# A change to a kernel

A Trainium2 kernel in raw Bass. Each change is traced through the code before it is run; then its result is given, and at the end why.

## The inputs

From the reference program:

~~~python
D_MODEL = 1024
BATCH = 1
SEQ = 512
DEPTH = 2
DEC_BATCH = 1
DEC_SEQ = 32
PAST_LEN = 256
CHUNK = 64
NORM_EPS = 1e-6
A_HEADS = 4
A_DK = 128
A_DV = 128
A_W = A_HEADS * A_DV
A_COLS = 4 * A_W + 2 * A_HEADS
FORGET_BIAS_LO = 3.0
FORGET_BIAS_HI = 6.0
B_HEADS = 8
B_KV = 2
B_GROUP = B_HEADS // B_KV
B_HD = 64
B_W = B_HEADS * B_HD
B_COLS = B_W + 2 * B_KV * B_HD
WINDOW = 128
WIN_CHUNKS = WINDOW // CHUNK
NUM_BUCKETS = 32
REL_MAX_DIST = 256
C_HEADS = 8
C_HD = 64
C_W = C_HEADS * C_HD
C_DECAY_LORA = 64
C_AAA_LORA = 64
C_GATE_LORA = 128
C_COLS = 3 * C_W + C_DECAY_LORA + C_AAA_LORA + C_GATE_LORA
GN_EPS = 64e-5
N_BRANCH = 3
IN_COLS = A_COLS + B_COLS + C_COLS + N_BRANCH * D_MODEL
D_FF = -(-8 * D_MODEL // (3 * 256)) * 256
kernel_name = 'hybrid_streaming_encoder_step'
~~~

The reference program's inputs, by name, type and shape:

~~~text
x_prompt: float32 [1, 512, 1024]
x_sample: float32 [1, 32, 1024]
cache_swa_k: float32 [2, 1, 128, 2, 64]
cache_swa_v: float32 [2, 1, 128, 2, 64]
state_mlstm_c: float32 [2, 1, 4, 128, 128]
state_mlstm_n: float32 [2, 1, 4, 128]
state_mlstm_m: float32 [2, 1, 4]
state_rwkv_s: float32 [2, 1, 8, 64, 64]
state_rwkv_shift: float32 [2, 1, 1, 1792]
w_in: float32 [2, 1024, 7688]
norm_mix_pre: float32 [2, 1024]
norm_mix_post: float32 [2, 1024]
norm_ffn_pre: float32 [2, 1024]
norm_ffn_post: float32 [2, 1024]
a_gate_bias: float32 [2, 8]
a_norm: float32 [2, 512]
rel_bias: float32 [32, 8]
b_sinks: float32 [2, 8]
c_mu: float32 [2, 1792]
c_w0: float32 [2, 512]
c_w_w2: float32 [2, 64, 512]
c_a0: float32 [2, 512]
c_w_a2: float32 [2, 64, 512]
c_w_g2: float32 [2, 128, 512]
c_k_k: float32 [2, 512]
c_k_a: float32 [2, 512]
c_r_k: float32 [2, 512]
c_gn_g: float32 [2, 512]
c_gn_b: float32 [2, 512]
w_branch_a: float32 [2, 512, 1024]
w_branch_b: float32 [2, 512, 1024]
w_branch_c: float32 [2, 512, 1024]
w_out: float32 [2, 1024, 1024]
w_ffn_in: float32 [2, 1024, 5632]
w_ffn_out: float32 [2, 2816, 1024]
~~~

## The kernel

This version passes the check below. Parts that the changes do not touch are left out, as marked.

~~~python
import math
from contextlib import ExitStack
import numpy as np
import concourse.bass as bass
from concourse import mybir
P = 128
D = 1024
TP, TS = 512, 32
T = TP + TS
DEPTH = 2
KD = D // P
A_H, A_W = 4, 512
# ... lines 13 to 17 left out
CT = C_COLS // P
# ... lines 19 to 28 left out
CW = TP + 1 + TS
# ... lines 30 to 44 left out
def shape_constants():
    c = {}
    c["ident"] = np.eye(P)
    c["ones"] = np.ones((P, P))
    c["headones"] = np.kron(np.eye(2), np.ones((64, 64)))
    s = np.arange(64)[:, None]
    t = np.arange(64)[None, :]
    both = lambda m: np.tile(m.astype(np.float64), (2, 1))
    c["lt_le"] = np.concatenate([both(s < t), both(s <= t)], axis=1)
# ... lines 54 to 56 left out
        level.append(both(same & (s % (2 * b) >= b) & (t % (2 * b) < b)))
    c["levels"] = np.concatenate(level, axis=1)
    c["level0_up"] = both((s // 2 == t // 2) & (s % 2 == 0) & (t % 2 == 1))
    c["level0_neg"] = -both((s // 2 == t // 2) & (s % 2 == 1) & (t % 2 == 0))
    c["eye64"] = both(s == t)
    a = np.arange(P)
    c["future_neg"] = np.where(a[:, None] > a[None, :], -1e30, 0.0)
# ... lines 64 to 72 stand in the diff
    c["sel"] = sel
    m = np.ones((P, T))
    m[:, 0:TP:P] = 0
    m[:, TP] = 0
    c["scan_rows"] = m
    rel = np.arange(256) - 63 - WINDOW
    half, exact = 16, 8
    n = np.abs(rel)
    far = exact + (np.log(np.maximum(n, 1).astype(np.float32) / np.float32(exact)) / math.log(256 / exact)
                   * (half - exact)).astype(np.int32)
    bucket = np.where(rel > 0, half, 0) + np.where(n < exact, n, np.minimum(far, half - 1))
    hot = np.zeros((P, 256))
    hot[np.clip(bucket, 0, 31), np.arange(256)] = 1
    c["bucket_hot"] = hot
    v = np.zeros((P, 8))
# ... lines 88 to 92 left out
    at, cols, parts = {}, 0, []
    for k, x in c.items():
        at[k] = (cols, x.shape[1])
        cols += x.shape[1]
        parts.append(x)
    return at, np.concatenate(parts, axis=1).astype(np.float32)
class Count:
    def __init__(self, sem):
        self.sem, self.value, self.seen = sem, 0, {}
# ... lines 102 to 123 left out
        self.empty = {r: Count(sem(f"{name}_emptied_by_{r}")) for r in ("act", "dve")}
        self.last = None
# ... lines 126 to 131 left out
        self.last = reader
# ... lines 133 to 142 left out
    out, used, at = [], 0, 0.0
# ... lines 144 to 193 left out
def view(ap, free, start=0):
    return bass.AP(tensor=ap.tensor, offset=ap.offset + start, ap=[list(ap.ap[0])] + [list(x) for x in free])
def build(nc, a, o):
# ... lines 197 to 207 left out
        at = base[0]
# ... lines 209 to 211 left out
    def place(name, shape, at, dt=F32):
        n = 4 * int(np.prod(shape[1:]))
        assert at + n <= limit, (name, at + n, limit)
        return nc.alloc_sbuf_tensor_at(name, shape, dt, offset=at)
    def fixed(name, shape, dt=F32):
        return place(name, shape, region(4 * int(np.prod(shape[1:]))), dt)
# ... lines 218 to 232 left out
    x = place("x", [P, KD, T], x_at)
    xnh_at = region(2 * 4 * KD * T)
    xh = place("xn_high", [P, KD, T], xnh_at, F32R)
    xl = place("xn_low", [P, KD, T], xnh_at + 4 * KD * T, F32R)
# ... lines 237 to 244 left out
    cc = place("c_cols", [P, CT, CW], cc_at)
    craw = place("c_raw", [P, 2, CW + 1], craw_at)
    acols = place("a_cols", [P, 16, T], acols_at)
    AK, AV, AO, AQ = 0, 4, 8, 12
    def worker(start):
        at = [start]
        def w(name, shape, dt=F32):
            t = place(name, shape, at[0], dt)
            at[0] += (4 * int(np.prod(shape[1:])) + 31) // 32 * 32
            return t
        w.end = lambda: at[0]
        return w
    w = worker(x_at)
# ... lines 258 to 262 left out
    merged = place("merged", [P, KD, T], x_at)
    w = worker(craw_at)
    decay_log, in_rate, kk, scratch, kprime, cum = (w(n, [P, 512]) for n in (
        "c_decay_log", "c_in_rate", "c_kk", "c_scratch", "c_kprime", "c_cum"))
    kap_r = w("c_kappa_r", [P, 4, 2, P])
    tanh_w = w("c_tanh_w", [64, P])
    vt, kt, bt = (w(n, [P, 512]) for n in ("c_v_tokens", "c_k_tokens", "c_b_tokens"))
    a_rb_at = w.end()
    a_rb = w("c_a_rb", [P, 8, 2, 64])
# ... lines 272 to 284 stand in the diff
    vb = w("b_values_odd", [P, 4, P])
    vcache = w("b_v_cache", [P, P])
    kout = w("b_k_out", [P, 2, P])
    assert w.end() <= acols_at + 4 * AQ * T
    w = worker(rest)
    gate_t = w("gate_tanh", [P, 2, T])
    prod = w("gate_product", [P, 2, T])
    assert w.end() <= acols_at + 4 * AQ * T
    w = worker(craw_at)
    y_dev = w("c_y_deviation", [P, 4, CW])
    y_rn = w("c_y_rsqrt", [P, 4, CW])
    y_sq = w("c_y_squares", [P, 2, CW])
    assert w.end() <= a_rb_at
    gate_c = place("gate_tanh_c", [P, KD, T], a_rb_at)
    assert a_rb_at + 4 * KD * T <= bh_at
    w = worker(a_work)
    r_li, r_m, r_g, r_in, r_nm, r_wk = (w(n, [P, T]) for n in ("a_li", "a_m", "a_g", "a_inter", "a_negm", "a_wk"))
    a_den = w("a_den", [P, 4, T])
    r_lf, r_f = a_den[:, 0, :], a_den[:, 1, :]
    dexp, qt, kw = (w(n, [P, 512]) for n in ("a_dexp", "a_q_inter", "a_k_weighted"))
    vo = w("a_values_ones", [P, 4, 256])
    cn = w("a_state", [P, 4, 256])
    a_cols_t = w("a_cols_tokens", [P, 8])
    a_dec = w("a_decay", [P, 4])
    m_prev = w("a_m_prev", [P, 8])
    g_last = w("a_g_last", [P, 8])
    ncol = w("a_n_col", [P, 4])
    assert w.end() <= acols_at
    squares = place("squares", [P, KD, T], acols_at)
    mixed = place("mixed", [P, KD, T], acols_at + 4 * KD * T)
    rstd = place("rstd", [P, T], a_work)
    w = worker(arena)
# ... lines 317 to 320 left out
    ffn_y = place("ffn_y", [P, KD, T], xnh_at)
    sq2 = place("squares_ffn", [P, KD, T], xnh_at + 4 * KD * T)
    w = worker(arena)
# ... lines 324 to 327 left out
    y_tok = place("y_tokens", [P, 5, D], arena)
    ctx = ExitStack()
    with ctx:
        gp = ctx.enter_context(nc.psum_tensor("psum_products", [P, 4, 512], F32))
        mp = [ctx.enter_context(nc.psum_tensor(f"psum_mixer{i}", [P, 512], F32)) for i in range(4)]
# ... lines 333 to 338 left out
        def C(name, lo=0, n=None):
            at, width = const_at[name]
            return cst[:, at + lo:at + (width if n is None else lo + n)]
        bank = [Bank(f"bank{i}", mp[i], sem) for i in range(4)]
# ... lines 343 to 353 left out
        def flow(name):
            if name not in flows:
                flows[name] = count(name)
            return flows[name]
# ... lines 358 to 377 left out
        def unit_parts(s):
            kind, l = s[0], s[1]
            def cols(src, c0, n=P, m0=0, rows=None):
                v = src[l] if rows is None else src[l, rows[0]:rows[1]]
                nk = v.shape[0] // P
                return ((slice(0, P), slice(0, nk), slice(m0, m0 + n)),
# ... lines 384 to 396 left out
            if kind == "branch":
                c0 = s[3] * P
                if s[2] == 1:
                    v = a["w_branch_b"][l].rearrange("(v m d) n -> v d m n", v=2, d=64)
                    return [((slice(64 * i, 64 * i + 64), slice(0, 4), slice(0, P)), v[i, :, :, c0:c0 + P])
# ... lines 402 to 424 left out
        def gv(t, n):
            return t[:, 0:4 * n].rearrange("p (f n) -> p f n", n=n)
# ... lines 427 to 431 left out
        def _(pe):
            def mm(out, lhsT, rhs, start=True, stop=True):
                return pe.matmul(out, lhsT, rhs, start=start, stop=stop, skip_group_check=True)
            def order_after(ins):
                chains["pe"].inc(ins)
                pe.wait_ge(chains["pe"].sem, chains["pe"].value)
# ... lines 438 to 533 left out
            def c_prep(l, g):
# ... lines 535 to 547 left out
                for f in range(4):
                    last = mm(mp[1][:, f * n:(f + 1) * n], lora[64:128, f * P:(f + 1) * P], cc[64:128, 12, at:at + n])
                bank[1].filled(last, "act", ("c_la", l, g))
                bank[0].claim(pe)
                for f in range(4):
                    last = pe.transpose(mp[0][0:n, f * P:(f + 1) * P], cc[:, 8 + f, at:at + n], C("ident"))
# ... lines 554 to 557 left out
            def c_scaled(l, g):
# ... lines 559 to 562 left out
                bank[3].filled(mm(mp[3][:, 0:4 * n], C("headones"), scratch[:, 0:4 * n]), "dve")
                flow("c_scaled").wait_next(pe, "pe")
                for b, src in ((1, kprime), (2, in_rate)):
                    bank[b].claim(pe)
                    for f in range(4):
                        last = pe.transpose(mp[b][0:n, f * P:(f + 1) * P], gv(src, n)[:, f, :], C("ident"))
                    bank[b].filled(last, "act")
            def heads():
                for p in range(4):
                    for q in range(2):
                        yield 2 * p + q, p, q
            def c_gram(l, g):
                n, at, nch, L = c_group(g)
                def grams(banks, src, q):
                    for p in range(4):
                        h = 2 * p + q
                        for c in range(nch):
                            out = mp[banks[h // 4]][64 * c:64 * c + L, (h % 4) * 2 * L:(h % 4 + 1) * 2 * L]
                            last = mm(out.rearrange("p (u t) -> p u t", u=2),
                                      gv(src, n)[64 * q:64 * q + 64, p, c * L:c * L + L],
                                      kap_r[64 * q:64 * q + 64, p, :, c * L:c * L + L])
# ... lines 584 to 589 left out
                for q in range(2):
                    for p in range(4):
                        for c in range(nch):
                            last = mm(mp[1][64 * c:64 * c + L, (2 * p + q) * L:(2 * p + q + 1) * L],
                                      kap_r[64 * q:64 * q + 64, p, 0, c * L:c * L + L],
                                      gv(in_rate, n)[64 * q:64 * q + 64, p, c * L:c * L + L])
                    if q == 0:
                        order_after(last)
# ... lines 598 to 607 left out
                order_after(ends[-1][1])
# ... lines 609 to 613 left out
            def c_level(l, g, k):
                n, at, nch, L = c_group(g)
                def by_head(b, lhsT, rhs, mark=None):
                    bank[b].claim(pe)
                    for h in range(8):
                        last = mm(mp[b][0:n, h * L:(h + 1) * L], lhsT[0:n, h, 0:n], rhs[0:n, h, 0:L])
# ... lines 620 to 634 left out
            def c_chain(l, g, c):
                n, at, nch, L = c_group(g)
                if g == 4:
                    pe.wait_ge(flow("c_state_in").sem, 16 * (l + 1))
                    bank[0].claim(pe)
                    for h, p, q in heads():
                        last = mm(mp[0][64 * q:64 * q + 64, p * 64:(p + 1) * 64], s_nat[64 * q:64 * q + 64, p, :],
                                  C("ident")[64 * q:64 * q + 64, 64 * q:64 * q + 64])
                    bank[0].filled(last, "dve")
                r = slice(64 * c, 64 * c + L)
                cur = (2 * g + c) % 2
                bank[0].claim(pe)
                for h in range(8):
                    last = mm(mp[0][r, h * 64:(h + 1) * 64], b_rk[r, h, 0, 0:L], vt[r, h * 64:(h + 1) * 64],
# ... lines 649 to 666 stand in the diff
                for h in range(8):
# ... lines 668 to 685 stand in the diff
                flow("c_state").wait_next(pe, "pe")
# ... lines 687 to 693 stand in the diff
                for b in range(2):
                    bank[first + b].claim(pe)
                    c0, c1 = (0, Y_CUT) if b == 0 else (Y_CUT, CW)
                    bank[first + b].filled(mm(mp[first + b][:, 0:c1 - c0], weights, src[:, c0:c1]), reader, mark)
            def c_variance(l, f):
                if f == 0:
                    bank[3].wait_emptied(pe, ("c_state", l, 4))
                over_sequence(0, C("headones"), cc[:, f, :], "dve")
# ... lines 702 to 704 left out
            def c_finish(l, f):
                if f == 0:
                    flow("c_gate_in").wait_next(pe, "pe")
                over_sequence(2 * (f % 2), lora[:, 512 + f * P:512 + (f + 1) * P], cc[:, 13, :], "dve")
                fill(2)
            def a_chunk(l, g):
# ... lines 711 to 715 left out
                for h in range(4):
                    last = mm(mp[0][0:n, h * n:(h + 1) * n], sel(h, n), r_g[0:4, at:at + n])
                bank[0].filled(last, "dve", ("a_g", l, g))
                bank[1].claim(pe)
                for h in range(4):
                    last = mm(mp[1][:, h * n:(h + 1) * n], sel(h, P), r_in[0:4, at:at + n])
                bank[1].filled(last, "dve")
                bank[2].claim(pe)
                mm(mp[2][0:n, 0:4], r_li[0:4, at:at + n], C("ident")[0:4, 0:4])
                bank[2].filled(mm(mp[2][0:n, 4:8], r_wk[0:4, at:at + n], C("ident")[0:4, 0:4]), "act")
                bank[3].claim(pe)
                for h in range(4):
                    last = mm(mp[3][0:n, h * n:(h + 1) * n], acols[:, AK + h, at:at + n], acols[:, AQ + h, at:at + n])
# ... lines 729 to 736 left out
            def a_chunk_out(l, g):
# ... lines 738 to 740 left out
                for h in range(4):
                    last = mm(mp[0][:, h * n:(h + 1) * n], sel(h, P), r_nm[0:4, at:at + n])
# ... lines 743 to 747 left out
                for b, c0, mark in ((3, P, ("a_den", l, g)), (2, 0, None)):
                    bank[b].claim(pe)
                    for h in range(4):
                        out = mp[b][:, h * n:(h + 1) * n]
                        mm(out, vo[0:n, h, c0:c0 + P], dexp[0:n, h * n:(h + 1) * n], stop=False)
                        last = mm(out, cn[:, h, c0:c0 + P], qt[:, h * n:(h + 1) * n], start=False)
                    bank[b].filled(last, "act", mark)
                for b in range(2):
# ... lines 756 to 758 left out
                    for i in range(2):
                        h = 2 * b + i
                        last = mm(mp[1 + b][:, i * 256:(i + 1) * 256], kw[0:n, h * P:(h + 1) * P], vo[0:n, h, :])
                    bank[1 + b].filled(last, "dve", ("a_state", l, g))
            def a_finish(l):
                for h in range(4):
                    fill(2)
                    flow("a_h_sq").wait_next(pe, "pe")
                    for b in range(2):
                        bk = 2 * (h % 2) + b
                        bank[bk].claim(pe)
                        bank[bk].filled(mm(mp[bk][:, 0:HALF], C("ones"), (r_li, r_wk)[h % 2][:, b * HALF:(b + 1) * HALF]),
# ... lines 771 to 897 left out
        def _(act):
            step = Lane(act, chains["act"])
            def fn(out, in_, f, **kw_):
                return act.activation(out, in_, f, **kw_)
            def split_high(n):
# ... lines 903 to 910 left out
                high_ready.inc(fn(wh[:, n % NSPLIT, 0:nk], wraw[:, unit_no[s] % NRAW, 0:nk], ACT.Copy))
# ... lines 912 to 914 left out
            def load_x():
                for k in range(1, KD, 2):
                    bank[3].read(act, "act")
                    step(fn(x[:, k, 0:TP], mp[3][:], ACT.Copy), bank[3].empty["act"])
                bank[0].read(act, "act")
                step(fn(x[:, :, TP:T], mp[0][:, 0:KD * TS].rearrange("p (k n) -> p k n", n=TS), ACT.Copy), bank[0].empty["act"])
                bank[0].read(act, "act")
                step(fn(prm[:, :, :], mp[0][:, 0:DEPTH * P].rearrange("p (l n) -> p l n", n=P)[:, :, 0:NPARAM], ACT.Copy),
# ... lines 923 to 940 left out
            def norm_pre(l, w_):
                norm(x, squares, "x" if l == 0 and w_ == 0 else "x_new")
                for k in range(KD):
                    xn_part.wait_next(act, "act")
                    xh_ready.inc(fn(xh[:, k, :], squares[:, k, :], ACT.Copy))
# ... lines 946 to 950 left out
            def cols_c(s):
# ... lines 952 to 956 left out
                step(fn(craw[:, j % 2, 1:1 + TP].rearrange("p (b n) -> p b n", b=2),
                        gp[:, 2 * pair:2 * pair + 2, 0:SPLIT_C], ACT.Copy))
                step(fn(craw[:, j % 2, TP + 2:TP + 2 + TS], gp[:, 2 * pair + 1, SPLIT_C:SPLIT_C + TS], ACT.Copy),
                     emptied["act"])
                at = PARAM_AT["state_rwkv_shift"] + j
                step(fn(craw[:, j % 2, TP + 1:TP + 2], prm[:, l, at:at + 1], ACT.Copy), flow("c_raw"))
            def c_shift_out(l):
                bank[0].read(act, "act")
                if l > 0:
                    act.wait_ge(flow("shift_stored").sem, 32 * l)
                step(fn(shift_rows[:], mp[0][0:2 * CT, 0:P], ACT.Copy), bank[0].empty["act"])
                step(fn(stats[0:1, 60:61], stats[0:1, 60:61], ACT.Copy), flow("shift_rows"))
            def c_prep(l, g):
                n, at, nch, L = c_group(g)
                if g == 0:
                    act.wait_ge(flow("c_col").sem, CT * (l + 1))
                    act.wait_ge(flow("a_state_stored").sem, 96 * (l + 1))
                step(fn(tanh_w[:, 0:n], cc[0:64, 12, at:at + n], ACT.Tanh), flow("c_tanh_w"))
                flow("c_kk_raw").wait_next(act, "act")
                step(fn(scratch[:, 0:4 * n], kk[:, 0:4 * n], ACT.Square), flow("c_kk_sq"))
                for b, dst in ((0, decay_log), (1, in_rate)):
                    bank[b].read(act, "act")
                    for f in range(4):
                        ins = fn(gv(dst, n)[:, f, :], mp[b][:, f * n:(f + 1) * n], ACT.Tanh, scale=0.5,
                                 bias=half_w0a0[:, l, 4 * b + f:4 * b + f + 1])
                        step(ins, bank[b].empty["act"] if f == 3 else None)
                bank[0].read(act, "act")
                step(fn(vt[0:n, :], mp[0][0:n, :], ACT.Copy), bank[0].empty["act"])
                step(fn(stats[0:1, 56:57], C("scalars", 3, 1)[0:1], ACT.Ln))
            def c_keys(l, g):
# ... lines 987 to 992 left out
                step(fn(en, cum[:, 0:4 * n], ACT.Exp, scale=-1.0))
                step(fn(cum[:, 0:4 * n], cum[:, 0:4 * n], ACT.Exp))
                step(fn(decay_log[:, 0:4 * n], decay_log[:, 0:4 * n], ACT.Exp), flow("c_exps"))
            def c_scaled(l, g):
                n, at, nch, L = c_group(g)
                for b, dst in ((1, kt), (2, bt)):
                    bank[b].read(act, "act")
                    step(fn(dst[0:n, :], mp[b][0:n, :], ACT.Copy), bank[b].empty["act"])
            def diagonal(dst, src, L, flow_name):
                step(fn(dst[0:L, :, 0:L], src[0:L, :, 0:L], ACT.Copy), flow(flow_name) if L < 64 else None)
                if L == 64:
                    step(fn(dst[64:128, :, 64:128], src[64:128, :, 0:64], ACT.Copy), flow(flow_name))
            def c_gram(l, g):
                n, at, nch, L = c_group(g)
                flow("c_a_masked").wait_next(act, "act")
                diagonal(a_bd, a_rb[:, :, 0, :], L, "c_a_bd")
            def c_level(l, g, k):
                n, at, nch, L = c_group(g)
                bank[1].wait_emptied(act, ("c_w", l, g, k))
                diagonal(w_bd, w_lev, L, "c_w_bd")
# ... lines 1013 to 1020 stand in the diff
                if before:
                    act.wait_ge(flow("c_state_stored").sem, 16 * before)
                step(fn(s_out[:, :, :], mp[3][:, 0:256].rearrange("p (f t) -> p f t", t=64), ACT.Copy),
                     bank[3].empty["act"])
            def c_gate_in(l):
                step(fn(cc[:, 13, :], cc[:, 13, :], ACT.Tanh, scale=0.5), flow("c_gate_tanh"))
# ... lines 1027 to 1038 left out
            def cols_a(s):
                l, j = s[1:]
                pair = product_done(s)
                if j < 16:
                    step(fn(halves(acols[:, (j + AQ) % 16, :]), pair_view(pair), ACT.Copy), emptied["act"])
# ... lines 1044 to 1047 left out
            def cols_b(s):
# ... lines 1049 to 1052 left out
                if j < 4:
                    step(fn(view(bq[:], [[4 * SPLIT_C, 2], [SPLIT_C, 4], [1, CHUNK]], CHUNK * j),
                            gp[:, 2 * pair:2 * pair + 2, 0:SPLIT_C].rearrange("p b (c t) -> p b c t", t=CHUNK), ACT.Copy))
                    step(fn(bq[:, 4 * TP + TS * j:4 * TP + TS * (j + 1)], gp[:, 2 * pair + 1, SPLIT_C:SPLIT_C + TS], ACT.Copy),
                         emptied["act"])
                    return
                step(fn(halves(bkv[:, j - 4, :]), pair_view(pair), ACT.Copy), emptied["act"])
# ... lines 1060 to 1068 left out
            def a_chunk(l, g):
                n, at = group(g)
                bank[2].read(act, "act")
                step(fn(a_cols_t[0:n, :], mp[2][0:n, 0:8], ACT.Copy), bank[2].empty["act"])
                step(fn(a_cols_t[0:n, 4:8], a_cols_t[0:n, 4:8], ACT.Copy, scale=P ** -0.5), flow("a_cols_t"))
# ... lines 1074 to 1076 left out
                for h in range(4):
                    step(fn(kw[0:n, h * P:(h + 1) * P], mp[0][0:n, h * P:(h + 1) * P], ACT.Copy,
                            scale=a_cols_t[0:n, 4 + h:5 + h]), bank[0].empty["act"] if h == 3 else None)
                bank[1].read(act, "act")
                step(fn(vo[0:n, :, 0:P], mp[1][0:n, :].rearrange("p (h v) -> p h v", v=P), ACT.Copy), bank[1].empty["act"])
            def a_chunk_out(l, g):
                n, at = group(g)
                bank[3].read(act, "act")
                step(fn(a_den[:, :, at:at + n], gv(mp[3], n), ACT.Abs), bank[3].empty["act"])
                bank[2].read(act, "act")
                step(fn(acols[:, AQ:AQ + 4, at:at + n], mp[2][:, 0:4 * n].rearrange("p (h t) -> p h t", t=n), ACT.Copy),
# ... lines 1088 to 1102 left out
            def b_values(l):
                flow("a_h").wait_next(act, "act")
                bank[0].read(act, "act")
                step(fn(va[:, 0:4, :], mp[0][:].rearrange("p (j d) -> p j d", d=P), ACT.Copy), bank[0].empty["act"])
                bank[2].read(act, "act")
                step(fn(kout[:, 0, :], mp[2][:, 0:P], ACT.Copy))
                step(fn(kout[0:TS, 1, :], mp[2][0:TS, P:2 * P], ACT.Copy))
                step(fn(va[0:TS, 4, :], mp[2][0:TS, 2 * P:3 * P], ACT.Copy), bank[2].empty["act"])
# ... lines 1111 to 1124 left out
            def gate(s):
                l, b, m = s[1:]
                i = GATES.index((b, m))
                if i == 0:
                    act.wait_ge(flow("b_stored").sem, 96 * (l + 1))
# ... lines 1130 to 1140 left out
            for s in plan:
# ... lines 1142 to 1163 left out
                elif kind == "mix":
                    pair = product_done(s)
                    step(fn(halves(mixed[:, s[2], :]), pair_view(pair), ACT.Copy), emptied["act"])
# ... lines 1167 to 1172 left out
                elif kind == "ffn_up":
                    act.wait_ge(emptied["dve"].sem, tiles[s][2])
                    step(fn(hid_h[:, s[2], :], ffn_p[:, s[2] % 2, :], ACT.Copy), flow("hidden_high"))
                elif kind == "ffn_out":
                    if s[3] == 2:
                        pair = product_done(s)
                        step(fn(halves(ffn_y[:, s[2], :]), pair_view(pair), ACT.Copy), emptied["act"])
                        sq_ready.inc(fn(sq2[:, s[2], :], ffn_y[:, s[2], :], ACT.Square))
                elif kind == "store_y":
                    for t in range(5):
# ... lines 1183 to 1185 left out
                        step(fn(y_tok[0:n, t, 512:1024], b.t[0:n, :], ACT.Copy), b.empty["act"])
# ... lines 1187 to 1196 left out
        def _(dve):
            step = Lane(dve, chains["dve"])
            tt, stt, ts = dve.tensor_tensor, dve.scalar_tensor_tensor, dve.tensor_scalar
            MUL, ADD, SUB, MAX, MIN = ALU.mult, ALU.add, ALU.subtract, ALU.max, ALU.min
# ... lines 1201 to 1213 left out
            def norm_pre(l, w_):
# ... lines 1215 to 1221 left out
                def low(k):
                    xh_ready.wait_next(dve, "dve")
                    step(tt(xl[:, k, :], squares[:, k, :], xh[:, k, :].bitcast(F32), SUB), xl_ready)
# ... lines 1225 to 1230 left out
            def norm_post(l, w_):
# ... lines 1232 to 1236 left out
                for k in range(KD):
                    step(stt(out=tmp[:, k, :], in0=src[:, k, :], scalar=prm[:, l, g0 + k:g0 + k + 1], in1=rstd[:],
                             op0=MUL, op1=MUL))
                    step(tt(x[:, k, :], x[:, k, :], tmp[:, k, :], ADD), flow("x_new"))
            def cols_c(s):
                l, j = s[1:]
                flow("c_raw").wait_next(dve, "dve")
                raw, d = craw[:, j % 2, :], cc[:, j, :]
                step(dve.tensor_copy(view(shift_out[:], [[CT, 2]], j), view(raw, [[TS + 1, 2]], TP)),
                     flow("shift_cols") if j == CT - 1 else None)
                step(tt(d, raw[:, 0:CW], raw[:, 1:CW + 1], SUB))
                mu = PARAM_AT["c_mu"] + j
                step(stt(out=cc[:, j, :], in0=d, scalar=prm[:, l, mu:mu + 1], in1=raw[:, 1:CW + 1], op0=MUL, op1=ADD),
                     flow("c_col"))
            C1 = -0.5 * math.exp(-0.5)
            def c_prep(l, g):
                n, at, nch, L = c_group(g)
                r4 = cc[:, 0:4, at:at + n]
                k4 = cc[:, 4:8, at:at + n]
                v4 = cc[:, 8:12, at:at + n]
                f4 = lambda t: t[:, 0:4 * n]
                if g == 0:
                    dve.wait_ge(flow("a_state_stored").sem, 96 * (l + 1))
                    step(dve.memset(diag[:], 0.0))
                step(tt(gv(kk, n), k4, view(prm[:, l, PARAM_AT["c_k_k"]:], [[1, 4], [0, n]]), MUL),
                     flow("c_kk_raw"))
                bank[2].read(dve, "dve")
                step(ts(f4(kprime), mp[2][:, 0:4 * n], 1e-24, None, MAX), bank[2].empty["dve"])
# ... lines 1265 to 1272 stand in the diff
            def c_keys(l, g):
                n, at, nch, L = c_group(g)
                r4 = cc[:, 0:4, at:at + n]
                k4 = cc[:, 4:8, at:at + n]
                f4 = lambda t: t[:, 0:4 * n]
                flow("c_rn").wait_next(dve, "dve")
                step(tt(f4(kk), f4(kk), f4(kprime), MUL))
                step(stt(out=gv(kprime, n), in0=gv(in_rate, n), scalar=-1.0, in1=view(prm[:, l, PARAM_AT["c_k_a"]:], [[1, 4], [0, n]]),
                         op0=ADD, op1=MUL))
                step(stt(out=gv(kprime, n), in0=gv(kprime, n), scalar=1.0, in1=k4, op0=ADD, op1=MUL), flow("c_kprime"))
                step(tt(f4(in_rate), f4(kk), f4(in_rate), MUL))
                flow("c_exps").wait_next(dve, "dve")
                en = rhs_z[:, :, :].rearrange("p a b -> p (a b)")[:, 0:4 * n]
                step(tt(kap_r[:, :, 0, 0:n], gv(kk, n), gv(decay_log, n), MUL))
                step(tt(kap_r[:, :, 1, 0:n], r4, gv(cum, n), MUL))
                step(tt(f4(in_rate), f4(in_rate), en, MUL))
                flow("c_rk").wait_next(dve, "dve")
                step(tt(f4(kprime), f4(kprime), en, MUL), flow("c_scaled"))
            def c_scaled(l, g):
                n, at, nch, L = c_group(g)
                v4 = cc[:, 8:12, at:at + n]
                bank[3].read(dve, "dve")
                step(tt(v4, gv(mp[3], n), v4, MUL), bank[3].empty["dve"])
            def level_mask(k, n, L):
                return view(C("levels")[0:n], [[0, 8], [1, L]], 64 * k)
            def c_gram(l, g):
                n, at, nch, L = c_group(g)
                masks = view(C("lt_le")[0:n], [[0, 4], [64, 2], [1, L]])
                def masked(b, dst, h0):
                    bank[b].read(dve, "dve")
                    step(tt(dst[0:n, h0:h0 + 4, :, 0:L], mp[b][0:n, 0:8 * L].rearrange("p (h u t) -> p h u t", u=2, t=L),
                            masks, MUL), bank[b].empty["dve"])
                masked(0, a_rb, 0)
                masked(3, a_rb, 4)
# ... lines 1307 to 1309 left out
                eye = view(C("eye64")[0:n], [[0, 8], [1, L]])
                step(tt(it_, a_rb[0:n, :, 0, 0:L], view(C("level0_up")[0:n], [[0, 8], [1, L]]), MUL))
                step(tt(it_, eye, it_, SUB))
                step(tt(i_, mp[1][0:n, 0:8 * L].rearrange("p (h t) -> p h t", t=L),
                        view(C("level0_neg")[0:n], [[0, 8], [1, L]]), MUL), bank[1].empty["dve"])
                step(tt(i_, i_, eye, ADD), flow("c_inv0"))
                masked(2, b_rk, 0)
                masked(0, b_rk, 4)
            def c_level(l, g, k):
# ... lines 1319 to 1322 left out
                step(tt(w_lev[0:n, :, 0:L], by_head(1), level_mask(k, n, L), MUL), bank[1].empty["dve"])
                if k < (5 if L == 64 else 4):
                    step(dve.tensor_copy(invT_bd[0:L, :, 0:L], invT[0:L, :, 0:L]), flow("c_invT_bd") if L < 64 else None)
                    if L == 64:
                        step(dve.tensor_copy(invT_bd[64:128, :, 64:128], invT[64:128, :, 0:64]), flow("c_invT_bd"))
                    bank[3].read(dve, "dve")
                    step(tt(i_, i_, by_head(3), SUB), bank[3].empty["dve"])
                bank[2].read(dve, "dve")
                step(tt(it_, it_, by_head(2), SUB), bank[2].empty["dve"])
# ... lines 1332 to 1341 stand in the diff
                bank[0].read(dve, "dve")
                step(dve.tensor_copy(rhs_z[r], mp[0][r, :].rearrange("p (h i) -> p h i", i=64)), bank[0].empty["dve"])
# ... lines 1344 to 1352 stand in the diff
            def c_variance(l, f):
                for b in range(2):
                    bank[b].read(dve, "dve")
                    c0, c1 = (0, Y_CUT) if b == 0 else (Y_CUT, CW)
                    step(stt(out=y_dev[:, f, c0:c1], in0=mp[b][:, 0:c1 - c0], scalar=-1.0 / 64, in1=cc[:, f, c0:c1],
                             op0=MUL, op1=ADD), bank[b].empty["dve"])
                step(dve.tensor_copy(stats[0:1, 61:62], stats[0:1, 61:62]), flow("c_dev"))
            def c_finish(l, f):
# ... lines 1361 to 1365 left out
                step(stt(out=d, in0=d, scalar=offset, in1=cc[:, 8 + f, :], op0=ADD, op1=ADD))
                for b in range(2):
# ... lines 1368 to 1370 left out
                    step(tt(cc[:, f, c0:c1], y_dev[:, f, c0:c1], mp[bk][:, 0:c1 - c0], MUL), bank[bk].empty["dve"])
                if f == 3:
                    step(dve.tensor_copy(stats[0:1, 61:62], stats[0:1, 61:62]), flow("c_h"))
            def a_rows(l):
                dve.wait_ge(emptied["act"].sem, tiles[("cols_a", l, 16)][2])
                q = slice(0, 4)
# ... lines 1377 to 1380 left out
                step(tt(r_lf[q, :], r_in[q, :], r_wk[q, :], SUB))
                step(dve.tensor_tensor_scan(r_f[q, :], C("scan_rows")[q], r_lf[q, :], 0.0, MUL, ADD))
                step(dve.tensor_tensor_scan(r_m[q, 0:TP], r_lf[q, 0:TP], r_li[q, 0:TP], 0.0, ADD, MAX))
                step(dve.tensor_tensor_scan(r_m[q, TP:T], r_lf[q, TP:T], r_li[q, TP:T], m_init[q, :], ADD, MAX))
                step(tt(r_g[q, :], r_f[q, :], r_m[q, :], SUB))
                step(tt(r_li[q, :], r_li[q, :], r_f[q, :], SUB))
                step(dve.memset(m_prev[:], 0.0))
                step(dve.tensor_copy(m_prev[q, 1:4], view(r_m[q, :], [[P, 3]], P - 1)))
                step(dve.tensor_copy(m_prev[q, 4:5], m_init[q, :]))
                step(dve.tensor_copy(g_last[q, 0:4], view(r_g[q, :], [[P, 4]], P - 1)))
                step(dve.tensor_copy(g_last[q, 4:5], r_g[q, T - 1:T]))
                for dst, src, edge in ((r_in, r_g, m_prev), (r_wk, r_li, g_last)):
                    step(tt(dst[q, 0:TP].rearrange("p (c t) -> p c t", t=P), src[q, 0:TP].rearrange("p (c t) -> p c t", t=P),
                            view(edge[q, :], [[1, 4], [0, P]]), ADD))
                    step(tt(dst[q, TP:T], src[q, TP:T], view(edge[q, :], [[0, TS]], 4), ADD))
                step(dve.memset(cn[:], 0.0))
                step(dve.memset(vo[:, :, P:256], 1.0), flow("a_exp_in"))
            def a_chunk(l, g):
                n, at = group(g)
                if g == 4:
                    dve.wait_ge(flow("a_state_in").sem, 32 * (l + 1))
                    step(dve.tensor_copy(cn[:, :, P:256], view(ncol[:], [[1, 4], [0, P]])), flow("a_n_spread"))
                flow("a_cols_t").wait_next(dve, "dve")
                bank[0].read(dve, "dve")
                for h in range(4):
                    step(stt(out=dexp[0:n, h * n:(h + 1) * n], in0=mp[0][0:n, h * n:(h + 1) * n], scalar=a_cols_t[0:n, h:h + 1],
                             in1=C("future_neg")[0:n, 0:n], op0=ADD, op1=ADD), bank[0].empty["dve"] if h == 3 else None)
                bank[1].read(dve, "dve")
                step(tt(gv(qt, n), acols[:, AQ:AQ + 4, at:at + n], gv(mp[1], n), MUL))
                step(dve.tensor_copy(a_dec[:], view(mp[1][:], [[n, 4]], n - 1)), bank[1].empty["dve"])
# ... lines 1411 to 1414 left out
            def a_chunk_out(l, g):
# ... lines 1416 to 1418 left out
                step(tt(a_den[:, :, at:at + n], a_den[:, :, at:at + n], gv(mp[0], n), MAX), bank[0].empty["dve"])
                for b in range(2):
                    bank[1 + b].read(dve, "dve")
                    for i in range(2):
                        h = 2 * b + i
                        step(stt(out=cn[:, h, :], in0=cn[:, h, :], scalar=a_dec[:, h:h + 1],
                                 in1=mp[1 + b][:, i * 256:(i + 1) * 256], op0=MUL, op1=ADD),
                             bank[1 + b].empty["dve"] if i else None)
            def a_finish(l):
                step(ts(a_den[:], a_den[:], 4e12, None, MIN), flow("a_den_ok"))
                flow("a_den_sq").wait_next(dve, "dve")
                for h in range(4):
                    for b in range(2):
# ... lines 1432 to 1434 left out
                        step(stt(out=cols_, in0=cols_, scalar=P * NORM_EPS, in1=mp[bk][:, 0:HALF], op0=MUL, op1=ADD),
                             bank[bk].empty["dve"])
            def a_norm(l):
                flow("a_o_tanh").wait_next(dve, "dve")
                g0 = PARAM_AT["a_norm"]
                for h in range(4):
                    flow("a_r").wait_next(dve, "dve")
                    hh = acols[:, AQ + h, :]
                    step(tt(hh, hh, a_den[:, h, :], MUL))
                    step(stt(out=hh, in0=acols[:, AO + h, :], scalar=1.0, in1=hh, op0=ADD, op1=MUL))
# ... lines 1445 to 1477 left out
            def branch(s):
                l, b, m = s[1:]
                i = GATES.index((b, m))
                if i == 0:
                    dve.wait_ge(flow("b_stored").sem, 96 * (l + 1))
# ... lines 1483 to 1543 left out
        def _(sp):
            with nc.allow_non_contiguous_dma(reason="small vectors"):
# ... lines 1546 to 1587 left out
                for s in plan:
# ... lines 1589 to 1616 left out
                    if kind == "c_state_out":
                        bank[3].wait_emptied(sp, ("c_state", l, s[2]))
# ... lines 1619 to 1713 left out
~~~

## The check

Each version is built for the chip and then run in the instruction-level simulator with its race detector on. The run must end, and the outputs must be finite and agree with the reference within bounds. A version can fail by a data race, a semaphore race, a deadlock, NaN or inf, wrong values, a read of memory that it has not written, or a refusal by the build. The simulator fills memory that was never written with NaN and refuses most reads of bytes that still belong to an earlier tile.

## Change 1, to the kernel above

~~~diff
--- before.py
+++ after.py
@@ -64,9 +64,6 @@
     m = np.ones((P, 512))
     m[:, ::64] = 0
     c["scan64"] = m
-    m = np.ones((P, 128))
-    m[:, ::32] = 0
-    c["scan32"] = m
     sel = np.zeros((P, 4 * P))
     for h in range(4):
         sel[h, h * P:(h + 1) * P] = 1
@@ -272,13 +269,13 @@
     b_rk = w("c_b_rk", [P, 8, 2, 64])
     inv, invT, w_lev, neg_z = (t[:].rearrange("p (h t) -> p h t", t=64) for t in (scratch, kk, in_rate, kprime))
     rhs_z = w("c_rhs_z", [P, 8, 64])
-    state = w("c_state", [P, 2, 4, 64])
+    state = w("c_state", [P, 2, 4, P])
     diag = w("c_block_diagonal", [P, 3, 8, P])
     a_bd, w_bd, invT_bd = diag[:, 0], diag[:, 1], diag[:, 2]
     bh_at = w.end()
     bh = w("b_heads", [P, 4, T])
     rest = (w.end() + 63) // 64 * 64
-    w = worker(rest)
+    w = worker(rest - 1024)
     pt0 = w("b_probsT_first", [P, 512])
     pt1 = w("b_probsT_second", [P, 512])
     va = w("b_values_even", [P, 5, P])
@@ -649,18 +646,14 @@
                               start=h == 0, stop=False)
                 order_after(last)
                 flow("c_state").wait_next(pe, "pe")
-                for q in (c, 1 - c):
-                    for p in range(4):
-                        last = mm(mp[0][r, (2 * p + q) * 64:(2 * p + q + 1) * 64],
-                                  kap_r[64 * q:64 * q + 64, p, 0, c * L:c * L + L],
-                                  state[64 * q:64 * q + 64, cur, p, :], start=False, stop=q != c)
-                    if q == c:
-                        order_after(last)
+                for p in range(4):
+                    last = mm(mp[0][r, p * P:(p + 1) * P], kap_r[:, p, 0, c * L:c * L + L], state[:, cur, p, :], start=False)
                 bank[0].filled(last, "dve")
                 bank[3].claim(pe)
-                for h, p, q in heads():
-                    last = mm(mp[3][64 * q:64 * q + 64, p * L:(p + 1) * L], state[64 * q:64 * q + 64, cur, p, :],
-                              kap_r[64 * q:64 * q + 64, p, 1, c * L:c * L + L], start=p == 0, stop=False)
+                for p in range(4):
+                    rates = kap_r[:, p, 1, c * L:c * L + L]
+                    last = mm(mp[3][:, p * 2 * L:(p + 1) * 2 * L], state[:, cur, p, :], view(rates, [[0, 2], [1, L]]),
+                              start=p == 0, stop=False)
                 order_after(last)
                 bank[1].claim(pe)
                 bank[0].claim(pe)
@@ -668,18 +661,16 @@
                     last = mm(mp[1][r, h * 64:(h + 1) * 64], invT[r, h, 0:L], rhs_z[r, h, :])
                 bank[1].filled(last, "dve")
                 bank[2].claim(pe)
-                for h, p, q in heads():
-                    mm(mp[2][64 * q:64 * q + 64, p * 64:(p + 1) * 64], kt[r, h * 64:(h + 1) * 64], vt[r, h * 64:(h + 1) * 64],
-                       start=p == 0, stop=False)
+                for p in range(4):
+                    mm(mp[2][:, p * P:(p + 1) * P], kt[r, p * P:(p + 1) * P], vt[r, p * P:(p + 1) * P], start=p == 0, stop=False)
                 bank[1].claim(pe)
-                for h, p, q in heads():
-                    last = mm(mp[2][64 * q:64 * q + 64, p * 64:(p + 1) * 64], bt[r, h * 64:(h + 1) * 64], neg_z[r, h, :],
-                              start=False)
+                for p in range(4):
+                    last = mm(mp[2][:, p * P:(p + 1) * P], bt[r, p * P:(p + 1) * P], view(neg_z[r, 2 * p, :], [[1, P]]), start=False)
                 bank[2].filled(last, "dve")
-                for h, p, q in heads():
-                    out = mp[3][64 * q:64 * q + 64, p * L:(p + 1) * L]
-                    mm(out, vt[r, h * 64:(h + 1) * 64], b_rk[r, h, 1, 0:L], start=False, stop=False)
-                    last = mm(out, neg_z[r, h, :], a_rb[r, h, 1, 0:L], start=False)
+                for p in range(4):
+                    out = mp[3][:, p * 2 * L:(p + 1) * 2 * L].rearrange("p (q t) -> p q t", q=2)
+                    mm(out, vt[r, p * P:(p + 1) * P], b_rk[r, 2 * p:2 * p + 2, 1, 0:L], start=False, stop=False)
+                    last = mm(out, view(neg_z[r, 2 * p, :], [[1, P]]), a_rb[r, 2 * p:2 * p + 2, 1, 0:L], start=False)
                 bank[3].filled(last, "act", ("c_y", l, g, c))
                 fill(2)
             def c_state_out(l, g):
@@ -687,7 +678,7 @@
                 cur = 0 if g == 3 else 1
                 bank[3].claim(pe)
                 for h, p, q in heads():
-                    last = mm(mp[3][64 * q:64 * q + 64, p * 64:(p + 1) * 64], state[64 * q:64 * q + 64, cur, p, :],
+                    last = mm(mp[3][64 * q:64 * q + 64, p * 64:(p + 1) * 64], state[64 * q:64 * q + 64, cur, p, 64 * q:64 * q + 64],
                               C("ident")[64 * q:64 * q + 64, 64 * q:64 * q + 64])
                 bank[3].filled(last, "act", ("c_state", l, g))
             def over_sequence(first, weights, src, reader, mark=None):
@@ -1013,8 +1004,10 @@
             def c_chain(l, g, c):
                 n, at, nch, L = c_group(g)
                 bank[3].read(act, "act")
-                step(fn(cc[:, 0:4, at + c * L:at + c * L + L], mp[3][:, 0:4 * L].rearrange("p (f t) -> p f t", t=L),
-                        ACT.Copy), bank[3].empty["act"])
+                for q in range(2):
+                    rows = slice(64 * q, 64 * q + 64)
+                    step(fn(cc[rows, 0:4, at + c * L:at + c * L + L], view(mp[3][rows, :], [[2 * L, 4], [1, L]], q * L), ACT.Copy),
+                         bank[3].empty["act"] if q else None)
             def c_state_out(l, g):
                 bank[3].read(act, "act")
                 before = 2 * l + g - 3
@@ -1265,8 +1258,10 @@
                 step(dve.tensor_copy(stats[0:1, 61:62], stats[0:1, 61:62]), flow("c_ss"))
                 bank[0].wait_emptied(dve, ("c_lw", l, g))
                 step(ts(f4(decay_log), f4(decay_log), C1, C1, MUL, ADD))
-                mask = C("scan64") if L == 64 else C("scan32")
-                step(dve.tensor_tensor_scan(f4(cum), mask[:, 0:4 * n], f4(decay_log), 0.0, MUL, ADD))
+                if L == 64:
+                    step(dve.tensor_tensor_scan(f4(cum), C("scan64")[:, 0:4 * n], f4(decay_log), 0.0, MUL, ADD))
+                for f in range(4 if L < 64 else 0):
+                    step(dve.tensor_tensor_scan(gv(cum, n)[:, f, :], C("ones", 0, L), gv(decay_log, n)[:, f, :], 0.0, MUL, ADD))
                 step(tt(f4(decay_log), f4(cum), f4(decay_log), SUB), flow("c_cum"))
                 bank[1].wait_emptied(dve, ("c_la", l, g))
                 step(ts(f4(in_rate), f4(in_rate), 0.5, 0.5, MUL, ADD))
@@ -1332,10 +1327,13 @@
             def c_chain(l, g, c):
                 n, at, nch, L = c_group(g)
                 if g == 0 and c == 0:
-                    step(dve.memset(state[:, 0], 0.0), flow("c_state"))
+                    step(dve.memset(state[:], 0.0), flow("c_state"))
                 if g == 4:
                     bank[0].read(dve, "dve")
-                    step(dve.tensor_copy(state[:, 0], mp[0][:, 0:256].rearrange("p (f i) -> p f i", i=64)), bank[0].empty["dve"])
+                    for q in range(2):
+                        rows = slice(64 * q, 64 * q + 64)
+                        step(dve.tensor_copy(state[rows, 0, :, 64 * q:64 * q + 64], mp[0][rows, 0:256].rearrange("p (f i) -> p f i", i=64)),
+                             bank[0].empty["dve"] if q else None)
                     step(dve.tensor_copy(stats[0:1, 61:62], stats[0:1, 61:62]), flow("c_state"))
                 r = slice(64 * c, 64 * c + L)
                 cur = (2 * g + c) % 2
@@ -1344,9 +1342,14 @@
                 bank[1].read(dve, "dve")
                 step(ts(neg_z[r], mp[1][r, :].rearrange("p (h i) -> p h i", i=64), -1.0, None, MUL), bank[1].empty["dve"])
                 bank[2].read(dve, "dve")
-                nxt = state[:, 1 - cur]
-                step(tt(nxt, state[:, cur], mp[2][:, 0:256].rearrange("p (f i) -> p f i", i=64), ADD), bank[2].empty["dve"])
-                step(tt(nxt, nxt, view(cum[:], [[n, 4], [0, 64]], c * L + L - 1), MUL), flow("c_state"))
+                for q in range(2):
+                    rows = slice(64 * q, 64 * q + 64)
+                    old, new = (state[rows, u, :, 64 * q:64 * q + 64] for u in (cur, 1 - cur))
+                    step(tt(new, old, view(mp[2][rows, :], [[P, 4], [1, 64]], 64 * q), ADD), bank[2].empty["dve"] if q else None)
+                for q in range(2):
+                    rows = slice(64 * q, 64 * q + 64)
+                    new = state[rows, 1 - cur, :, 64 * q:64 * q + 64]
+                    step(tt(new, new, view(cum[rows, :], [[n, 4], [0, 64]], c * L + L - 1), MUL), flow("c_state") if q else None)
             def c_gate_in(l):
                 flow("c_gate_tanh").wait_next(dve, "dve")
                 step(ts(cc[:, 13, :], cc[:, 13, :], 0.5, 0.5, MUL, ADD), flow("c_gate_in"))
~~~

### Trace

1. The diff, in order.
 - Constants: `scan32` (128 columns, 512 bytes) goes.
 - SBUF: `state` grows from `[P, 2, 4, 64]` to `[P, 2, 4, P]`. The worker holding `pt0`, `pt1`, `va`, `vb`, `vcache`, `kout` starts at `rest - 1024`.
 - PE `c_chain`: per-head matmuls on banks 0, 2 and 3 become per-pair matmuls. One `order_after` goes.
 - PE `c_state_out`: reads the diagonal block of `state`.
 - ACT `c_chain`: two half-partition copies from bank 3.
 - DVE `c_prep`: for L = 32, four scans over `ones`.
 - DVE `c_chain`: memset of all of `state`; half-partition loads, adds and decays.

2. `scan32`. Does a short scan still have its mask? For g = 4, n = L = 32, and the four new scans each cover 32 columns with initial 0.0. `C("ones", 0, L)` lies within a 128-column constant. The old mask was zero every 32 columns, so it restarted at the same four places. Closed.

3. Size of `state`: 2*4*64*4 = 2048 bytes becomes 4096. `diag`, `bh_at`, `bh` and `rest` therefore move up by 2048 relative to `a_rb_at`. The check `a_rb_at + 4 * KD * T <= bh_at` only gains room. `y_dev` ends before `a_rb_at`, which does not move relative to `craw_at`.

4. Bounds of the moved worker. `bh` is 4*544*4 = 8704 bytes, a multiple of 32 and 64. `rest` is its end rounded up to 64, so at most 63 bytes separate them. `worker(rest - 1024)` puts `pt0` 1024 bytes lower, inside `bh` apart from any rounding pad. With no pad, `pt0[:, 0:256]` has the bytes of `bh[:, 3, 288:544]`, because 8704 - 1024 = 7680 bytes is element 1920 = 3*544 + 288. With the largest 32-byte pad the shift is eight elements. The other tensors follow after `pt0`'s 2048 bytes and lie above `rest`.

5. Is the `bh` tail dead while `pt0` is in use? The names and the branch weights answer part of this. `w_branch_b` is split as `(v m d)` with d = 64 and four values of m. That matches `bh`'s 128 partitions and four rows, each over T = 544 positions. So `bh[:, 3, 288:544]` is branch input for m = 3, positions 288 to 543. `pt0` holds transposed probabilities, and `bq` is laid out in 64-query chunks. Eight heads times 64 queries is 512 columns, exactly `pt0`'s width, so the aliased half is real data.

6. A middle trip. The chunk of positions 320 to 383 leaves its m = 3 result in the `bh` tail. The chunk 384 to 447 then needs new probabilities in `pt0`, whose first 256 columns cover that tail. The result for 320 to 383 is lost. The last trip, positions 512 to 543, can write over tail results of the chunks before it. The lines that write `bh` and `pt0` are left out. Only a schedule holding back all 256 tail positions until the last `pt0` read would avoid the loss, and no printed line shows one.

7. Would the overwrite appear as a race first? That needs a `bh` write and the next `pt0` write or read with nothing ordering them. The printed convention attaches a bank's `empty` increment to the instruction that drains it, and PE calls `claim` before refilling. If the next chunk reuses the output bank before filling the `pt0` bank, the two are ordered and the result is simply lost. The deciding lines are left out, so a race remains possible. The overwritten bytes are finite probabilities, so NaN is not the expected form.

8. Does the build refuse? The worker needs 2048 + 2048 + 2560 + 2048 + 512 + 1024 = 10240 bytes. It ends at `rest + 9216`, against `acols_at + 4*AQ*T`. The absolute total cannot be formed, since `acols_at` is set in left-out lines. Explicit placement already aliases tensors throughout, so overlap alone trips no printed assertion.

9. Bank 0. `kap_r[:, p, 0, ...]` is K = 128 and `state[:, cur, p, :]` is 128 by 128. Do off-diagonal blocks contribute? `step(dve.memset(state[:], 0.0), flow("c_state"))` zeroes both slots at g = 0 of each layer, and later writes touch only the diagonals. The output `mp[0][r, p*P:(p+1)*P]` is heads 2p and 2p+1. The removed `order_after` separated two row tiles; one K = 128 tile replaces both, and the earlier `order_after(last)` remains. Closed.

10. Bank 3. For L = 64 each p takes 128 columns, 512 fp32 in all, one full bank. `view(rates, [[0, 2], [1, L]])` repeats the moving columns. Row half q, column block q is the wanted product, and ACT reads offset q*L with step 2L. The first matmul covers all four quadrants, so its start clears the bits for later p, as the Trainium skill's PSUM page states for a bank and its written quadrants. `order_after` separates K = 128 from the row-tiled additions. Closed.

11. Bank 2. The pair product is 128 by 128, and DVE reads only diagonal blocks through `[[P, 4], [1, 64]]` at 64*q. `neg_z[r, 2 * p, :]` widened to 128 contiguous columns spans two adjacent 64-column heads. The empty increment sits on q = 1 of the adds, and `c_state` on q = 1 of the decays, one each per chunk as before. Closed.

12. State input and output. At g = 4, `cur` is (8 + 0) % 2 = 0, and the load fills slot 0's diagonals, slot 0's off-diagonals being zero still. `c_state_out` takes block 64*q. Closed.

13. Weighing. The recurrence rewrite is consistent. The `pt0` shift places live probabilities over the last quarter-kilobyte of elements of `bh`, which would corrupt branch B for late positions in both layers. Finite wrong outputs are the likeliest first failure, with a data race between a `bh` write and `pt0` traffic second.

Verdict before the run: it gives wrong values (chance of passing: 10 in 100).

### Result

The version read memory that it had not written, or went out of bounds.

~~~text
RuntimeError: Attempt to read data for sbuf tensor b_heads_94 (id: 51) accessed memory that's potentially conflicting with
  - b_probsT_first_95 (line 212, 
~~~

## Trying a fix

Step 4 found the overlap: the cut message has a read of `b_heads` meeting `b_probsT_first`, which `worker(rest - 1024)` lays over its tail. The repair must restore separation without the 2048 extra bytes of `state`; updating one block-diagonal slot in place supplies that.

~~~diff
--- before.py
+++ after.py
@@ -270,5 +270,5 @@
     inv, invT, w_lev, neg_z = (t[:].rearrange("p (h t) -> p h t", t=64) for t in (scratch, kk, in_rate, kprime))
     rhs_z = w("c_rhs_z", [P, 8, 64])
-    state = w("c_state", [P, 2, 4, P])
+    state = w("c_state", [P, 4, P])
     diag = w("c_block_diagonal", [P, 3, 8, P])
     a_bd, w_bd, invT_bd = diag[:, 0], diag[:, 1], diag[:, 2]
@@ -276,5 +276,5 @@
     bh = w("b_heads", [P, 4, T])
     rest = (w.end() + 63) // 64 * 64
-    w = worker(rest - 1024)
+    w = worker(rest)
     pt0 = w("b_probsT_first", [P, 512])
     pt1 = w("b_probsT_second", [P, 512])
@@ -640,5 +640,4 @@
                     bank[0].filled(last, "dve")
                 r = slice(64 * c, 64 * c + L)
-                cur = (2 * g + c) % 2
                 bank[0].claim(pe)
                 for h in range(8):
@@ -648,10 +647,10 @@
                 flow("c_state").wait_next(pe, "pe")
                 for p in range(4):
-                    last = mm(mp[0][r, p * P:(p + 1) * P], kap_r[:, p, 0, c * L:c * L + L], state[:, cur, p, :], start=False)
+                    last = mm(mp[0][r, p * P:(p + 1) * P], kap_r[:, p, 0, c * L:c * L + L], state[:, p, :], start=False)
                 bank[0].filled(last, "dve")
                 bank[3].claim(pe)
                 for p in range(4):
                     rates = kap_r[:, p, 1, c * L:c * L + L]
-                    last = mm(mp[3][:, p * 2 * L:(p + 1) * 2 * L], state[:, cur, p, :], view(rates, [[0, 2], [1, L]]),
+                    last = mm(mp[3][:, p * 2 * L:(p + 1) * 2 * L], state[:, p, :], view(rates, [[0, 2], [1, L]]),
                               start=p == 0, stop=False)
                 order_after(last)
@@ -676,8 +675,7 @@
             def c_state_out(l, g):
                 flow("c_state").wait_next(pe, "pe")
-                cur = 0 if g == 3 else 1
                 bank[3].claim(pe)
                 for h, p, q in heads():
-                    last = mm(mp[3][64 * q:64 * q + 64, p * 64:(p + 1) * 64], state[64 * q:64 * q + 64, cur, p, 64 * q:64 * q + 64],
+                    last = mm(mp[3][64 * q:64 * q + 64, p * 64:(p + 1) * 64], state[64 * q:64 * q + 64, p, 64 * q:64 * q + 64],
                               C("ident")[64 * q:64 * q + 64, 64 * q:64 * q + 64])
                 bank[3].filled(last, "act", ("c_state", l, g))
@@ -1333,9 +1331,8 @@
                     for q in range(2):
                         rows = slice(64 * q, 64 * q + 64)
-                        step(dve.tensor_copy(state[rows, 0, :, 64 * q:64 * q + 64], mp[0][rows, 0:256].rearrange("p (f i) -> p f i", i=64)),
+                        step(dve.tensor_copy(state[rows, :, 64 * q:64 * q + 64], mp[0][rows, 0:256].rearrange("p (f i) -> p f i", i=64)),
                              bank[0].empty["dve"] if q else None)
                     step(dve.tensor_copy(stats[0:1, 61:62], stats[0:1, 61:62]), flow("c_state"))
                 r = slice(64 * c, 64 * c + L)
-                cur = (2 * g + c) % 2
                 bank[0].read(dve, "dve")
                 step(dve.tensor_copy(rhs_z[r], mp[0][r, :].rearrange("p (h i) -> p h i", i=64)), bank[0].empty["dve"])
@@ -1345,9 +1342,9 @@
                 for q in range(2):
                     rows = slice(64 * q, 64 * q + 64)
-                    old, new = (state[rows, u, :, 64 * q:64 * q + 64] for u in (cur, 1 - cur))
-                    step(tt(new, old, view(mp[2][rows, :], [[P, 4], [1, 64]], 64 * q), ADD), bank[2].empty["dve"] if q else None)
+                    new = state[rows, :, 64 * q:64 * q + 64]
+                    step(tt(new, new, view(mp[2][rows, :], [[P, 4], [1, 64]], 64 * q), ADD), bank[2].empty["dve"] if q else None)
                 for q in range(2):
                     rows = slice(64 * q, 64 * q + 64)
-                    new = state[rows, 1 - cur, :, 64 * q:64 * q + 64]
+                    new = state[rows, :, 64 * q:64 * q + 64]
                     step(tt(new, new, view(cum[rows, :], [[n, 4], [0, 64]], c * L + L - 1), MUL), flow("c_state") if q else None)
             def c_gate_in(l):
~~~

One slot of 4*128*4 = 2048 bytes gives `bh` and `rest` their old distance from `craw_at`, and with the worker at `rest` again `pt0` starts past `bh`. The new risk is the in-place update. Both sets of PE reads of `state` precede `order_after(last)` and the bank 2 products, which DVE awaits before its add; PE awaits `c_state` before the next reads. Semaphore counts stay. A fault in the pair matmuls, hidden by the first, is the remaining doubt. Chance of passing: 85 in 100.

The patched version passed the check.

The run confirms that separating `pt0` from `bh` removes the refused read, and the pair matmuls agree with the reference; the patched version was not run on a chip. The patch cures the fault and gives up the second `state` slot. "The repair must restore separation without the 2048 extra bytes" asks too much: the worker at `rest - 1024` passed its assertion, so at most 1024 bytes had to be found.

## Why change 1 failed

The rule that decides is the check's own: most reads of bytes that another tile has since taken are refused, and this read of `b_heads` was. Before the change, `w = worker(rest)` protected these bytes, because `rest` lies at or past the end of `bh`. That `bh` was written there first, then `pt0`, is likely but not shown: the lines that write and read the two are left out. On that order a chip would be harmed too: the read would return bytes of `pt0` in place of the values written to `bh`. Not run on a chip.

The trace in hindsight. Steps 4 to 6 found the real overlap, and their sizes recount correctly. The wrong step is 13, "Finite wrong outputs are the likeliest first failure". It assumed that the corrupted read would be carried through to the outputs, but the check refuses such a read before any comparison.

Step 8 came close: "overlap alone trips no printed assertion" is true, but it tests only the build. Places that alias, such as `gate_t` over `pt0`, pass this refusal when each name is written again before it is read. Step 6 described the likely order for `bh`: a write, a write through the alias, then a need for the first data.

Step 7 left a race possible and step 13 placed it second; the message shows none, and the patched version removes that overlap. The pass also bears out the pair products of steps 9 to 11, now with one `state` slot updated in place.

To carry over. When a change lays a placed buffer over a neighbour, compute the shared columns and check whether either is read there after the other has been written, with no new write of its own in between. Under this check most such reads are refused before wrong values can reach an output.
